# A change to a kernel

A Trainium2 kernel in Tile. Each change is traced through the code before it is run; then its result is given, and at the end why.

## The inputs

From the reference program:

~~~python
D_MODEL = 2048
BATCH = 1
SEQ = 128
DEPTH = 1
DEC_BATCH = 1
DEC_SEQ = 256
PAST_LEN = 128
GRID_W = 64
D_MIX = D_MODEL
D_HY = D_MIX // 2
HY_ORDER = 2
HY_SHORT = 3
HY_BANDS = 16
HY_EMB_DIM = 1 + 2 * HY_BANDS
HY_FILTER_HIDDEN = 64
HY_SIN_FREQ = 1.0
HY_WINDOW_SHIFT = 0.05
HY_DECAY_MIN = 3.07
HY_DECAY_MAX = 15.35
D_GDN = D_MIX - D_HY
GDN_HEADS = 8
GDN_DK = D_GDN // GDN_HEADS
GDN_DV = D_GDN // GDN_HEADS
GDN_SHORT = 3
GDN_CHUNK = 64
W_IN_COLS = 3 * D_HY + 4 * D_GDN + 4 * GDN_HEADS
D_FF = 5632
N_MOD = 9
RMS_EPS = 1e-6
POS_BASE = 10000.0
kernel_name = 'hyena_gdn_macaron_prefix_flow_step'
~~~

## The kernel

This version passes the check below. Parts that the changes do not touch are left out, as marked.

~~~python
import math
from contextlib import ExitStack
import numpy as np
import concourse.bass as bass
import concourse.tile as tile
from concourse import mybir
F32 = mybir.dt.float32
F32R = mybir.dt.float32r
BF16 = mybir.dt.bfloat16
AF = mybir.ActivationFunctionType
ALU = mybir.AluOpType
PSUM = bass.MemoryType.PSUM
DRAM = bass.MemoryType.DRAM
P = 128
D = 2048
KT = D // P
NP_ = 128
NS = 256
T = NP_ + NS
FF = 5632
NBLK = FF // 512
NMOD = 9
DH = 1024
HEADS = 8
EPS = 1e-6
GRID_W = 64
BANDS = 16
HID = 64
PE_ROWS = (0, 2, 3, 5, 7, 8, 10, 12, 13, 15)
LEVELS = (2, 4, 8, 16, 32, 64)
SEG = ((0, NP_), (NP_, T))
_IN = ["x_prompt", "x_sample", "state_gdn", "c", "c_ctx", "ada_w", "ada_b", "norm_pre", "norm_post",
# ... lines 33 to 35 left out
_OUT = [(1, NP_, D), (1, NS, D), (1, 1, 2, HEADS, 128, 128)]
def constants():
    f4 = np.float32
# ... lines 39 to 42 left out
    col = np.tile(np.arange(GRID_W, dtype=f4), rows)
# ... lines 44 to 51 left out
    ident = np.eye(P)
# ... lines 53 to 58 left out
    lv = np.zeros((P, len(LEVELS), 2, P))
    for a, s in enumerate(LEVELS):
        blk, half = i // (2 * s), (i // s) % 2
        for d in range(2):
            lv[:, a, d, :] = (blk[:, None] == blk[None, :]) & (half[:, None] == 1 - d) & (half[None, :] == d)
    one = np.zeros((P, 2, P))
    one[:, 0, :] = -1.0 * ((i[:, None] % 2 == 0) & (i[None, :] == i[:, None] + 1))
    one[:, 1, :] = -1.0 * ((i[:, None] % 2 == 1) & (i[None, :] == i[:, None] - 1))
    c["tri"] = np.concatenate([tri_f, tri_b, strict_f, strict_b], axis=1).astype(f4)
    c["lv"] = np.concatenate([one.reshape(P, -1), lv.reshape(P, -1)], axis=1).astype(f4)
    def dft(n):
        t = np.arange(n)
        f = np.arange(n)
        ang = 2.0 * math.pi * ((t[:, None] * f[None, :]) % (2 * n)) / (2 * n)
        alt = (-1.0) ** t
        im = -np.sin(ang)
        im[:, 0] = alt
        fwd = np.concatenate([np.cos(ang), im], axis=1)
        gr = np.cos(ang.T) / n
        gr[0] *= 0.5
        gi = -np.sin(ang.T) / n
        gi[0] = alt / (2 * n)
        return fwd, np.concatenate([gr, gi], axis=0)
# ... lines 82 to 86 left out
    feats, tt = [], []
# ... lines 88 to 97 left out
class Builder:
    def __init__(self, ctx, tc, ins, outs, dbg=None):
        self.ctx, self.tc, self.nc = ctx, tc, tc.nc
        self.I, self.O = ins, outs
        self.dbg = dbg or {}
        self.side, self.rate, self.credit = None, 0.0, 0.0
    def pool(self, stack, name, bufs=1, **kw):
        return stack.enter_context(self.tc.tile_pool(name=name, bufs=bufs, **kw))
    def dump(self, name, ap):
        if name in self.dbg:
            self.nc.sync.dma_start(out=self.dbg[name], in_=ap)
    def aux(self, name="aux"):
        return self.psa.tile([P, 512], F32, tag="aux", name=name)
    def acc(self):
        return self.psm.tile([P, T], F32, tag="mm", name="mm")
    def split(self, hi, lo, src):
        self.nc.scalar.copy(out=hi, in_=src)
        self.nc.vector.tensor_tensor(out=lo, in0=src, in1=hi, op=ALU.subtract)
    def unit(self, src, cols=256):
# ... lines 117 to 122 left out
        raw = self.wp.tile([P, 4, 256], F32, tag="raw", name="raw", bufs=3)
        self.nc.sync.dma_start(out=raw[:, :nk, :cols], in_=src.rearrange("(k p) n -> p k n", p=P))
        hi = self.wp.tile([P, 4, 256], F32R, tag="hi", name="hi", bufs=3)
        lo = self.wp.tile([P, 4, 256], F32R, tag="lo", name="lo", bufs=3)
        self.split(hi[:, :nk, :cols], lo[:, :nk, :cols], raw[:, :nk, :cols])
        return hi, lo
    def mm3(self, out, w, k, c, xh, xl, first, last):
        hi, lo = w
        t = self.nc.tensor
        t.matmul(out, hi[:, k, c], xh, start=first, stop=False)
        t.matmul(out, hi[:, k, c], xl, start=False, stop=False)
        t.matmul(out, lo[:, k, c], xh, start=False, stop=last)
    def proj(self, mats, xh, xl, order=(0, 1, 2, 3)):
        mats = [(m + (256,))[:3] for m in mats]
        res = [[self.acc() for _ in range(max(1, m[2] // P))] for m in mats]
        for a, kg in enumerate(order):
            us = [self.unit(w[kg * 512:kg * 512 + 512, c0:c0 + n], n) for w, c0, n in mats]
            for k in range(4):
                kk = kg * 4 + k
                for pts, u, m in zip(res, us, mats):
                    for n, pt in enumerate(pts):
                        wd = min(P, m[2])
                        self.mm3(pt[:wd], u, k, slice(n * P, n * P + wd), xh[:, kk], xl[:, kk],
                                 a == 0 and k == 0, a == len(order) - 1 and k == 3)
        return res
    def setup(self):
        nc, I = self.nc, self.I
        cst = self.cst
        base = cst.tile([P, 256], F32, name="base")
        nc.sync.dma_start(out=base, in_=I["base"])
        self.ident, self.ones = base[:, 0:P], base[:, P:2 * P]
        small = cst.tile([P, 4], F32, name="small")
# ... lines 155 to 158 left out
        self.sel = cst.tile([P, 4], F32, name="sel")
        self.pick = cst.tile([P, 2, 32], F32, name="pick")
# ... lines 161 to 166 left out
        mh = cst.tile([P, 16], F32, name="mh")
        nc.vector.memset(mh, -0.5)
        self.mhalf = mh
# ... lines 170 to 181 left out
        vec = cst.tile([P, tot], F32, name="vec")
        self.vec = {}
        o = 0
        with ExitStack() as st:
            rp = self.pool(st, "rows")
            rt = rp.tile([P, ng, P], F32, name="rt")
# ... lines 188 to 201 left out
        cs = cst.tile([P, KT, 32], F32, name="cs")
# ... lines 203 to 206 left out
        self.modT = cst.tile([P, NMOD, 2, KT], F32, name="modT")
        nc.vector.tensor_scalar(out=self.vec["gconv"], in0=self.vec["gconv"], scalar1=0.5, scalar2=None, op0=ALU.mult)
        nc.vector.tensor_scalar(out=self.vec["onorm"], in0=self.vec["onorm"], scalar1=0.5, scalar2=None, op0=ALU.mult)
    def load_x(self, x):
        nc, I = self.nc, self.I
        rows = NS // GRID_W
        with ExitStack() as st:
            pl = self.pool(st, "xl")
            po = pl.tile([P, 8 * (rows + GRID_W)], F32, tag="po", name="po")
# ... lines 216 to 218 left out
            for t in range(3):
                for hf in range(2):
                    c = slice(hf * DH, hf * DH + DH)
                    xt = pl.tile([P, DH], F32, tag="xt", name="xt", bufs=2)
# ... lines 223 to 239 left out
    def ada(self, m, pool, pe=(), acc=None):
# ... lines 241 to 244 left out
        if pe:
            pa = self.psm.tile([P, 512], F32, tag="mm", name="ada")
        if acc is not None:
            acc, extra = acc[:, :2], acc[:, 2]
        else:
            acc = pool.tile([P, 2, D], F32, tag="acc", name="acc", bufs=1)
        for kt in range(KT):
            for hf in range(2):
                if pe and (2 * kt + hf) % 6 < 2:
                    aw = extra[:, hf * DH:hf * DH + DH]
                else:
                    aw = pool.tile([P, DH], F32, tag="aw", name="aw", bufs=4 if pe else 2)
# ... lines 257 to 279 left out
        sb = pool.tile([P, 512], F32, tag="asb", name="asb", bufs=1)
        nc.scalar.copy(out=sb, in_=pa)
        pt = self.aux()
# ... lines 283 to 290 left out
    def drain_side(self):
        while self.side is not None:
            if next(self.side, self) is self:
                self.side = None
    def rms(self, pool, get, n, const, dim_tag):
        nc = self.nc
        ps = self.aux("sums")
        for i in range(n):
            sq = pool.tile([P, T], F32, tag="sq", name="sq", bufs=5)
# ... lines 300 to 302 left out
        sb = pool.tile([P, T], F32, tag="sq", name="ssb", bufs=5)
        nc.vector.tensor_copy(out=sb, in_=ps[:, :T])
        pt = self.aux("tok")
        for t in range(3):
            nc.tensor.matmul(pt[:, t:t + 1], sb[:, t * P:t * P + P], const, start=True, stop=True)
        r = pool.tile([P, 4], F32, tag="r4", name="r4", bufs=2)
# ... lines 309 to 311 left out
    def coef(self, pool, i):
        ab = pool.tile([P, 2, KT], F32, tag="ab", name="ab", bufs=2)
        g = self.vec["pre"][:, i * KT:i * KT + KT]
        for v in range(2):
            self.nc.vector.scalar_tensor_tensor(out=ab[:, v], in0=self.modT[:, 3 * i + 1, v], scalar=1.0, in1=g,
                                                op0=ALU.add, op1=ALU.mult)
        return ab
    def modulate(self, pool, i, k, ab, x, rb, hh, hl):
        nc = self.nc
        h = pool.tile([P, T], F32, tag="h", name="h", bufs=3)
        nc.vector.tensor_tensor(out=h, in0=x[:, k], in1=rb[:, :T], op=ALU.mult)
        for v, (a, b) in enumerate(SEG):
            nc.scalar.activation(out=h[:, a:b], in_=h[:, a:b], func=AF.Identity,
                                 bias=self.modT[:, 3 * i, v, k:k + 1], scale=ab[:, v, k:k + 1])
        self.split(hh[:, k], hl[:, k], h)
    def operands(self):
        return (self.big.tile([P, KT, T], F32R, tag="b24", name="hh"),
                self.big.tile([P, KT, T], F32R, tag="b24", name="hl"))
    def prenorm(self, pool, x, i):
        rb = self.rms(pool, lambda k: x[:, k], KT, self.c_d, "d")
        ab = self.coef(pool, i)
        hh, hl = self.operands()
        for k in range(KT):
            self.modulate(pool, i, k, ab, x, rb, hh, hl)
        return hh, hl
    def fold_start(self, pool, x, i, half, last=False):
        nc = self.nc
        pg = pool.tile([P, 2, KT], F32, tag="pg", name="pg", bufs=1)
# ... lines 340 to 344 left out
        if not last:
            for k in range(KT):
                sq = pool.tile([P, T], F32, tag="sq", name="sq", bufs=5)
                nc.scalar.activation(out=sq, in_=x[:, k], func=AF.Square)
                self.add_sum(3, k, sq)
    def add_sum(self, q, k, sq):
        self.nc.tensor.matmul(self.f["ps"][32 * q:32 * q + 32, :T], self.ones[:, :32], sq, start=k == 0, stop=k == KT - 1)
    def fold(self, k, y):
        nc, f = self.nc, self.f
        sq = f["pool"].tile([P, T], F32, tag="sq", name="sq", bufs=5)
# ... lines 355 to 360 left out
        xy = f["pool"].tile([P, T], F32, tag="sq", name="xy", bufs=5)
        nc.gpsimd.tensor_tensor(out=xy, in0=y, in1=f["x"][:, k], op=ALU.mult)
        sy = f["pool"].tile([P, T], F32, tag="sq", name="sy", bufs=5)
        nc.scalar.activation(out=sy, in_=y, func=AF.Square)
        return sums + [(1, k, xy), (2, k, sy)]
    def spread(self, r):
        rb = self.aux("rb")
        for t in range(3):
            self.nc.tensor.matmul(rb[:, t * P:t * P + P], r[:, t:t + 1].to_broadcast([P, P]), self.ident, start=True, stop=True)
        return rb
    def fold_end(self):
        nc, f = self.nc, self.f
        tt, ts, st = nc.vector.tensor_tensor, nc.vector.tensor_scalar, nc.vector.scalar_tensor_tensor
        n = 32 if f["last"] else P
        sb = f["pool"].tile([P, T], F32, tag="sq", name="ssb", bufs=5)
        nc.vector.tensor_copy(out=sb[:n], in_=f["ps"][:n, :T])
        pt = self.aux("tok")
# ... lines 378 to 380 left out
        r = f["pool"].tile([P, 3, 3], F32, tag="r3", name="r3", bufs=1)
        r1, r2, s = r[:, 0], r[:, 1], r[:, 2]
        ts(out=s, in0=m[:, :, 0], scalar1=EPS, scalar2=None, op0=ALU.add)
# ... lines 384 to 386 left out
        tt(out=s, in0=m[:, :, 2], in1=r1, op=ALU.mult)
        st(out=s, in0=m[:, :, 1], scalar=2.0, in1=s, op0=ALU.mult, op1=ALU.add)
        tt(out=s, in0=s, in1=r1, op=ALU.mult)
        st(out=s, in0=s, scalar=EPS, in1=m[:, :, 3], op0=ALU.add, op1=ALU.add)
        nc.gpsimd.tensor_tensor(out=r2, in0=s, in1=self.mhalf[:, :3], op=ALU.pow)
        return r1, r2
    def bridge(self, pool, x, y, i):
        nc = self.nc
        ab = self.coef(pool, i)
        r1, r2 = self.fold_end()
        b1, b2 = self.spread(r1), self.spread(r2)
        hh, hl = self.operands()
        for k in range(KT):
            w = pool.tile([P, T], F32, tag="h", name="w", bufs=3)
            nc.vector.tensor_tensor(out=w, in0=y[:, k], in1=b1[:, :T], op=ALU.mult)
            nc.gpsimd.tensor_tensor(out=x[:, k], in0=x[:, k], in1=w, op=ALU.add)
            self.modulate(pool, i, k, ab, x, b2, hh, hl)
        return hh, hl
    def ffn(self, l, x, hh, hl, last=False):
        nc = self.nc
        wg, wu, wd = (self.I[n][0, l] for n in ("ffn_wg", "ffn_wu", "ffn_wd"))
        yacc = self.big.tile([P, KT, T], F32, tag="b24", name="yacc")
        def up_gate(j):
            gh = self.gp.tile([P, 4, T], F32R, tag="gh", name="gh", bufs=2)
            gl = self.gp.tile([P, 4, T], F32R, tag="gl", name="gl", bufs=2)
            for pp in range(2):
# ... lines 413 to 418 left out
                for n in range(2):
                    i = pp * 2 + n
                    sg = self.gp.tile([P, T], F32, tag="sg", name="sg", bufs=2)
                    nc.scalar.activation(out=sg, in_=pg[n], func=AF.Silu)
                    gt = self.gp.tile([P, T], F32, tag="gt", name="gt", bufs=2)
# ... lines 424 to 461 left out
    def emit_start(self, x):
        nc = self.nc
        self.xt = self.big.tile([P, 3, D], F32, tag="b24", name="xt")
        self.yt = self.big.tile([P, 3, D], F32, tag="b24", name="yt")
        for k in range(KT):
            self.by_token(self.xt, k, x[:, k])
    def by_token(self, dst, k, src):
        pt = self.aux()
        for t in range(3):
            self.nc.tensor.transpose(pt[:, t * P:t * P + P], src[:, t * P:t * P + P], self.ident)
        self.nc.scalar.copy(out=dst[:, :, k * P:k * P + P], in_=pt[:, :T].rearrange("p (t f) -> p t f", t=3))
    def emit(self, k, y):
        self.by_token(self.yt, k, y)
    def emit_end(self):
        nc = self.nc
        r1, _ = self.fold_end()
        for t in range(3):
            dst = self.O[0][0] if t == 0 else self.O[1][0, (t - 1) * P:t * P]
            for hf in range(2):
                c = slice(hf * DH, hf * DH + DH)
                nc.vector.scalar_tensor_tensor(out=self.xt[:, t, c], in0=self.yt[:, t, c], scalar=r1[:, t:t + 1],
                                               in1=self.xt[:, t, c], op0=ALU.mult, op1=ALU.add)
                nc.sync.dma_start(out=dst[:, c], in_=self.xt[:, t, c])
    def sine(self, pool, out, x, bias):
        nc = self.nc
        n = x.shape[0]
        a = pool.tile([P, T], F32, tag="sin", name="sa", bufs=2)
        k = pool.tile([P, T], F32, tag="sin", name="sk", bufs=2)
# ... lines 490 to 502 left out
    def filters(self, pool):
        nc, I = self.nc, self.I
        cst = self.cst
        fe = pool.tile([P, T], F32, tag="sin", name="fe", bufs=2)
        nc.sync.dma_start(out=fe[:1 + 2 * BANDS], in_=I["feats"])
        wm = pool.tile([HID, 2 * HID + 2], F32, tag="wm", name="wm")
# ... lines 509 to 512 left out
        tn = pool.tile([P, 3], F32, tag="tn", name="tn")
        nc.sync.dma_start(out=tn, in_=I["tneg"])
        fwd = pool.tile([P, 10 * P], F32, tag="fwd", name="fwd")
        nc.sync.dma_start(out=fwd, in_=I["fwd"])
        fp, fs = fwd[:, :2 * P], fwd[:, 2 * P:].rearrange("p (k f) -> p k f", k=2)
        w3 = self.big.tile([P, 6 * DH], F32, tag="b24", name="w3")
# ... lines 519 to 522 left out
        h1 = pool.tile([HID, T], F32, tag="h1", name="h1")
        h2 = pool.tile([HID, T], F32, tag="h2", name="h2")
# ... lines 525 to 530 left out
        self.nrm = cst.tile([P, 2, 2, 8], F32, name="nrm")
        self.ny = self.dram.tile([2, 2, DH], F32, name="ny")
        self.spec = self.dram.tile([2, 4, P, 3, 2, 256], F32, name="spec")
        hsd2 = self.big.tile([P, 2, 2, 3, 512], F32, tag="b24", name="hsd")
        for o in range(2):
            pn = self.psm.tile([P, 512], F32, tag="mm", name="pn")
            for half in range(2):
                cs = slice(half * 512, half * 512 + 512)
                hsd = hsd2[:, half]
                ab = pool.tile([P, 3, 512], F32, tag="fab", name="fab", bufs=1)
                for t in range(3):
                    win = pool.tile([P, 512], F32, tag="win", name="win", bufs=2)
                    nc.scalar.activation(out=win, in_=dec[:, o, cs], func=AF.Exp, scale=tn[:, t:t + 1])
                    hf = []
                    for d in range(2):
# ... lines 546 to 548 left out
                        h = pool.tile([P, 512], F32, tag=f"fh{d}", name="fh", bufs=1)
# ... lines 550 to 565 left out
                for slot in range(3):
                    ev = pool.tile([P, 2, 512], F32, tag="fev", name="fev", bufs=2)
# ... lines 568 to 581 left out
                for gi, ks in enumerate(((0,), (1, 2))):
# ... lines 583 to 586 left out
                    er = pool.tile([1, 512], F32, tag="er", name="er", bufs=1)
# ... lines 588 to 590 left out
    def conv3(self, u, pt, w):
        nc = self.nc
        nc.scalar.activation(out=u, in_=pt, func=AF.Identity, scale=w(1))
        for a, b in SEG:
            nc.vector.scalar_tensor_tensor(out=u[:, a + 1:b], in0=pt[:, a:b - 1], scalar=w(0), in1=u[:, a + 1:b],
                                           op0=ALU.mult, op1=ALU.add)
            nc.vector.scalar_tensor_tensor(out=u[:, a:b - 1], in0=pt[:, a + 1:b], scalar=w(2), in1=u[:, a:b - 1],
                                           op0=ALU.mult, op1=ALU.add)
    def gates(self, pl, pt):
        nc, I = self.nc, self.I
        sb = pl.tile([32, T], F32, tag="gsb", name="gsb")
# ... lines 602 to 606 left out
        prm = pl.tile([P, 2, 2, HEADS], F32, tag="gprm", name="gprm")
# ... lines 608 to 610 left out
        mk = lambda nm: pl.tile([P, 2, 3, HEADS], F32, tag=nm, name=nm)
        x, e, s, s2, g, beta = (mk(n) for n in ("gx", "ge", "gs", "gs2", "gg", "gbeta"))
        tt, ts, st = nc.vector.tensor_tensor, nc.vector.tensor_scalar, nc.vector.scalar_tensor_tensor
# ... lines 614 to 617 left out
        ts(out=beta, in0=beta, scalar1=1.0, scalar2=None, op0=ALU.add)
        nc.vector.reciprocal(out=beta, in_=beta)
        nc.scalar.activation(out=e, in_=x, func=AF.Abs)
        ts(out=e, in0=e, scalar1=80.0, scalar2=None, op0=ALU.min)
        nc.scalar.activation(out=e, in_=e, func=AF.Exp, scale=-1.0)
        ts(out=s, in0=e, scalar1=2.0, scalar2=None, op0=ALU.add)
        nc.vector.reciprocal(out=s, in_=s)
        tt(out=s, in0=s, in1=e, op=ALU.mult)
        tt(out=s2, in0=s, in1=s, op=ALU.mult)
        ts(out=e, in0=s2, scalar1=2.0 / 17.0, scalar2=2.0 / 15.0, op0=ALU.mult, op1=ALU.add)
# ... lines 628 to 630 left out
        tt(out=e, in0=e, in1=s, op=ALU.mult)
        st(out=g, in0=x, scalar=0.0, in1=e, op0=ALU.max, op1=ALU.add)
# ... lines 633 to 644 left out
        tt(out=flat(ekd), in0=pc[:, 48:96], in1=flat(cp), op=ALU.subtract)
        nc.scalar.activation(out=flat(egc), in_=pc[:, 0:48], func=AF.Exp)
        nc.scalar.activation(out=flat(egl), in_=pc[:, 48:96], func=AF.Exp)
        nc.scalar.activation(out=ekd, in_=ekd, func=AF.Exp)
        negc = mk("negc")
        ts(out=negc, in0=egc, scalar1=-1.0, scalar2=None, op0=ALU.mult)
        self.gd = dict(g=g, beta=beta, egc=egc, egl=egl, ekd=ekd, negc=negc)
    def gdn_pair(self, pl, p, hh, hl, ymix):
        nc, I = self.nc, self.I
        tt, ts, st = nc.vector.tensor_tensor, nc.vector.tensor_scalar, nc.vector.scalar_tensor_tensor
        mm = nc.tensor.matmul
        win = I["w_in"][0]
        gcv = self.vec["gconv"]
        if p == 0:
            self.gbuf = self.big.tile([P, 2, 8, T], F32, tag="b24", name="gbuf")
        gb = self.gbuf[:, p % 2]
        qkv = gb[:, 0:4].rearrange("p (i h) t -> p i h t", i=2)
        ktok = gb[:, 4:6].rearrange("p a (b k) -> p (a b) k", k=P).rearrange("p (t h) k -> p t h k", t=3)
        vtok = gb[:, 6:8].rearrange("p a (b k) -> p (a b) k", k=P).rearrange("p (t h) k -> p t h k", t=3)
        vT = pl.tile([P, 2, T], F32, tag="vT", name="vT", bufs=1)
        for i in range(3):
            pts, = self.proj([(win, 3 * DH + i * DH + p * 256)], hh, hl)
            for n in range(2):
# ... lines 668 to 670 left out
                th = pl.tile([P, T], F32, tag="th", name="th", bufs=2)
# ... lines 672 to 674 left out
        for i in range(2):
            for n in range(2):
                sq = pl.tile([P, T], F32, tag="th", name="gsq", bufs=2)
# ... lines 678 to 686 left out
        nk = pl.tile([P, 2, 3, 2], F32, tag="nk", name="nk", bufs=2)
        rk = pl.tile([P, 2, 3, 2], F32, tag="rk", name="rk", bufs=2)
        fl = lambda a: a.rearrange("p i t h -> p (i t h)")
        ts(out=fl(nk), in0=pn[:, :12], scalar1=EPS, scalar2=None, op0=ALU.add)
        nc.gpsimd.tensor_tensor(out=fl(rk), in0=fl(nk), in1=self.mhalf[:, :12], op=ALU.pow)
        tt(out=nk, in0=nk, in1=rk, op=ALU.mult)
        sqk = nk[:, 1]
        hs = slice(2 * p, 2 * p + 2)
        g = {k: v[:, :, :, hs] for k, v in self.gd.items()}
        sc = pl.tile([P, 3, 2, 3, 2], F32, tag="sc", name="sc", bufs=2)
        cj, bk, kd_s = sc[:, 0], sc[:, 1], sc[:, 2]
# ... lines 698 to 701 left out
        for i, dst in ((1, ktok), (2, vtok)):
            for n in range(2):
                pt = self.aux()
                for t in range(3):
                    nc.tensor.transpose(pt[:, t * P:t * P + P], (qkv[:, 1, n] if i == 1 else vT[:, n])[:, t * P:t * P + P],
                                        self.ident)
                src = pt[:, :T].rearrange("p (t k) -> p t k", t=3)
                if i == 1:
                    nc.scalar.copy(out=dst[:, :, n], in_=src)
                else:
                    tt(out=dst[:, :, n], in0=src, in1=sqk[:, :, n:n + 1].to_broadcast([P, 3, P]), op=ALU.mult)
        dts, att = [], []
        for t in range(3):
            tok = slice(t * P, t * P + P)
            dt, at_ = self.gdn_inverse(pl, t, tok, qkv, g, cj, rk)
            dts.append(dt)
            att.append(at_)
        def vnew(t_of, rhs):
            pv = self.aux("pv")
            for d in range(2):
                for h in range(2):
                    u = d * 2 + h
                    mm(pv[:, u * P:u * P + P], dts[t_of(d)][:, u], rhs(d, h), start=True, stop=True)
            vn = pl.tile([P, 4, P], F32, tag="vn", name="vn", bufs=2)
            for d in range(2):
                tt(out=vn[:, 2 * d:2 * d + 2], in0=pv[:, d * 256:d * 256 + 256].rearrange("p (h v) -> p h v", h=2),
                   in1=bk[:, d, t_of(d)].unsqueeze(2).to_broadcast([P, 2, P]), op=ALU.mult)
            return vn
        def state(t_of, vn, old):
            kd = pl.tile([P, 4, P], F32, tag="kd", name="kd", bufs=1)
            for d in range(2):
                tt(out=kd[:, 2 * d:2 * d + 2], in0=ktok[:, t_of(d)],
                   in1=kd_s[:, d, t_of(d)].unsqueeze(2).to_broadcast([P, 2, P]), op=ALU.mult)
            pS = self.aux("pS")
            for u in range(4):
                mm(pS[:, u * P:u * P + P], kd[:, u], vn[:, u], start=True, stop=True)
            S = pl.tile([P, 4, P], F32, tag="S", name="S", bufs=2)
            if old is None:
                nc.scalar.copy(out=S, in_=pS.rearrange("p (u v) -> p u v", u=4))
            else:
                for d in range(2):
                    for h in range(2):
                        u = d * 2 + h
                        st(out=S[:, u], in0=old[:, u], scalar=g["egl"][:, d, t_of(d), h:h + 1], in1=pS[:, u * P:u * P + P],
                           op0=ALU.mult, op1=ALU.add)
            return S
        osum = pl.tile([P, 3, 2, P], F32, tag="osum", name="osum", bufs=1)
# ... lines 749 to 751 left out
        for h in range(2):
            for d in range(2):
                mm(po[:, h * P:h * P + P], att[0][:, d * 2 + h], vn[:, d * 2 + h], start=d == 0, stop=d == 1)
        nc.scalar.copy(out=osum[:, 0], in_=po[:, :256].rearrange("p (h v) -> p h v", h=2))
        S = state(z0, vn, None)
        for d in range(2):
            nc.sync.dma_start(out=self.O[2][0, 0, d, hs].rearrange("h k v -> k h v"), in_=S[:, 2 * d:2 * d + 2])
        S = pl.tile([P, 4, P], F32, tag="S", name="S", bufs=2)
        for d in range(2):
            nc.sync.dma_start(out=S[:, 2 * d:2 * d + 2], in_=I["state_gdn"][0, 0, d, hs].rearrange("h k v -> k h v"))
        for step in range(2):
            t_of = lambda d: 1 + (step if d == 0 else 1 - step)
            pk, pq = self.aux("pk"), self.aux("pq")
            for d in range(2):
# ... lines 766 to 770 left out
            v2 = pl.tile([P, 4, P], F32, tag="kd", name="v2", bufs=1)
            qs = pl.tile([P, 4, P], F32, tag="qs", name="qs", bufs=1)
# ... lines 773 to 783 left out
            for d in range(2):
                os_ = osum[:, t_of(d)]
                pod = po[:, d * 256:d * 256 + 256].rearrange("p (h v) -> p h v", h=2)
                if step == 0:
                    tt(out=os_, in0=pod, in1=qs[:, 2 * d:2 * d + 2], op=ALU.add)
                else:
                    tt(out=qs[:, 2 * d:2 * d + 2], in0=pod, in1=qs[:, 2 * d:2 * d + 2], op=ALU.add)
                    tt(out=os_, in0=os_, in1=qs[:, 2 * d:2 * d + 2], op=ALU.add)
            if step == 0:
                S = state(t_of, vn, S)
        ss = pl.tile([P, 3, 3, 2], F32, tag="ss", name="ss", bufs=2)
        rq, ssum, fac = ss[:, 0], ss[:, 1], ss[:, 2]
        ts(out=rq, in0=rk[:, 0], scalar1=P ** -0.5, scalar2=None, op0=ALU.mult)
        for t in range(3):
            for h in range(2):
                junk = pl.tile([P, P], F32, tag="junk", name="junk", bufs=1)
                nc.scalar.activation(out=junk, in_=osum[:, t, h], func=AF.Square, accum_out=ssum[:, t, h:h + 1])
        tt(out=fac, in0=rq, in1=rq, op=ALU.mult)
        tt(out=fac, in0=fac, in1=ssum, op=ALU.mult)
        ts(out=fac, in0=fac, scalar1=1.0 / P, scalar2=EPS, op0=ALU.mult, op1=ALU.add)
        f6 = lambda a: a.rearrange("p t h -> p (t h)")
        nc.gpsimd.tensor_tensor(out=f6(fac), in0=f6(fac), in1=self.mhalf[:, :6], op=ALU.pow)
        tt(out=fac, in0=fac, in1=rq, op=ALU.mult)
        tt(out=osum, in0=osum, in1=fac.unsqueeze(3).to_broadcast([P, 3, 2, P]), op=ALU.mult)
        for h in range(2):
            pt = self.aux()
            for t in range(3):
                nc.tensor.transpose(pt[:, t * P:t * P + P], osum[:, t, h], self.ident)
            nc.scalar.activation(out=ymix[:, 8 + 2 * p + h], in_=pt[:, :T], func=AF.Identity, scale=self.vec["onorm"])
    def gdn_gate(self, pl, p, hh, hl, ymix):
        nc = self.nc
        z, = self.proj([(self.I["w_in"][0], 6 * DH + p * 256)], hh, hl)
        for n in range(2):
            zs = pl.tile([P, T], F32, tag="th", name="zs", bufs=2)
            nc.scalar.activation(out=zs, in_=z[n], func=AF.Tanh, scale=0.5)
            nc.vector.scalar_tensor_tensor(out=zs, in0=zs, scalar=1.0, in1=z[n], op0=ALU.add, op1=ALU.mult)
            y = ymix[:, 8 + 2 * p + n]
            nc.vector.tensor_tensor(out=y, in0=y, in1=zs, op=ALU.mult)
    def gdn_inverse(self, pl, t, tok, qkv, g, cj, rk):
        nc = self.nc
        mm = nc.tensor.matmul
        tt, ts, st = nc.vector.tensor_tensor, nc.vector.tensor_scalar, nc.vector.scalar_tensor_tensor
        pe = self.aux("pe")
        gm = pl.tile([P, 4, P], F32, tag="gm", name="gm", bufs=1)
        for d in range(2):
            for h in range(2):
                u = d * 2 + h
                ts(out=gm[:, u], in0=self.strict[d], scalar1=g["g"][:, d, t, h:h + 1], scalar2=None, op0=ALU.mult)
                mm(pe[:, u * P:u * P + P], gm[:, u], self.tri[d], start=True, stop=True)
        et = pl.tile([P, 4, P], F32, tag="et", name="et", bufs=1)
        nc.scalar.activation(out=et, in_=pe.rearrange("p (u i) -> p u i", u=4), func=AF.Exp)
        for d in range(2):
            sgn = 1 if d == 0 else -1
            nc.gpsimd.affine_select(out=et[:, 2 * d:2 * d + 2], in_=et[:, 2 * d:2 * d + 2], pattern=[[0, 2], [sgn, P]],
                                    compare_op=ALU.is_ge, fill=0.0, base=0, channel_multiplier=-sgn)
        pg = self.aux("pg")
        for h in range(2):
            mm(pg[:, h * 256:h * 256 + 256], qkv[:, 1, h, tok], qkv[:, 0:2, h, tok], start=True, stop=True)
        at = pl.tile([P, 4, P], F32, tag="at", name="at", bufs=2)
        att = pl.tile([P, 4, P], F32, tag="att", name="att", bufs=4)
        for d in range(2):
            for h in range(2):
                u = d * 2 + h
                st(out=at[:, u], in0=pg[:, h * 256 + P:h * 256 + 256], scalar=cj[:, d, t, h:h + 1], in1=et[:, u],
                   op0=ALU.mult, op1=ALU.mult)
                st(out=att[:, u], in0=pg[:, h * 256:h * 256 + P], scalar=rk[:, 1, t, h:h + 1], in1=et[:, u],
                   op0=ALU.mult, op1=ALU.mult)
        dt = pl.tile([P, 4, P], F32, tag="dt", name="dt", bufs=4)
        dm = pl.tile([P, 4, P], F32, tag="dm", name="dm", bufs=2)
        for d in range(2):
            us = slice(2 * d, 2 * d + 2)
            tt(out=dt[:, us], in0=at[:, us], in1=self.one[:, d:d + 1].to_broadcast([P, 2, P]), op=ALU.mult)
        tt(out=dt, in0=dt, in1=self.ident.unsqueeze(1).to_broadcast([P, 4, P]), op=ALU.add)
        pb = self.aux("pb")
        p3 = pb.rearrange("p (u i) -> p u i", u=4)
        def flip(dst, src):
            for u in range(4):
                nc.tensor.transpose(p3[:, u], src[:, u], self.ident)
            nc.scalar.copy(out=dst, in_=p3)
        flip(dm, dt)
        for a, s in enumerate(LEVELS):
            for u in range(4):
                mm(p3[:, u], at[:, u], dm[:, u], start=True, stop=True)
            zc = pl.tile([P, 4, P], F32, tag="zc", name="zc", bufs=2)
            tt(out=zc.rearrange("p (d h) i -> p d h i", d=2), in0=p3.rearrange("p (d h) i -> p d h i", d=2),
               in1=self.lv[:, a].unsqueeze(2).to_broadcast([P, 2, 2, P]), op=ALU.mult)
            if a + 1 < len(LEVELS):
                for u in range(4):
                    mm(p3[:, u], dt[:, u], zc[:, u], start=True, stop=True)
                tt(out=dm, in0=dm, in1=p3, op=ALU.subtract)
                flip(dt, dm)
            else:
                for u in range(4):
                    mm(p3[:, u], zc[:, u], dt[:, u], start=True, stop=True)
                tt(out=dt, in0=dt, in1=p3, op=ALU.subtract)
        return dt, att
    def long_conv(self, pl, u, o, q):
        nc = self.nc
        mm = nc.tensor.matmul
        tt, st = nc.vector.tensor_tensor, nc.vector.scalar_tensor_tensor
        sp = pl.tile([P, 3, 2, 256], F32, tag="sp", name="sp", bufs=1)
        nc.sync.dma_start(out=sp, in_=self.spec[o, q])
        ny = pl.tile([1, 2, 256], F32, tag="ny", name="ny", bufs=2)
        nc.sync.dma_start(out=ny, in_=self.ny[o:o + 1, :, q * 256:q * 256 + 256])
        tok = pl.tile([P, 3, 256], F32, tag="tok", name="tok", bufs=2)
# ... lines 889 to 908 left out
        w = pl.tile([P, 3, 256], F32, tag="w", name="w", bufs=1)
        for slot in range(3):
# ... lines 911 to 913 left out
            w2 = pl.tile([P, 256], F32, tag="w2", name="w2", bufs=2)
# ... lines 915 to 920 left out
        for d in range(2):
# ... lines 922 to 924 left out
            for e in range(2):
                mm(py[:, 0:P], yf[:, 2, e, ds_], self.gp_[:, e], start=e == 0, stop=e == 1)
            for n, (e, f) in enumerate(((0, 0), (0, 1), (1, 0), (1, 1))):
                mm(py[:, P:T], yf[:, f, e, ds_], self.gs[:, e * 2 + f], start=n == 0, stop=n == 3)
            nc.scalar.activation(out=u[:, d], in_=u[:, d], func=AF.Identity, scale=hb[:, o * 8 + c:o * 8 + c + 1])
            for v, (a, b) in enumerate(SEG):
                st(out=u[:, d, a:b], in0=py[:, a:b], scalar=self.nrm[:, o, v, c:c + 1], in1=u[:, d, a:b],
                   op0=ALU.mult, op1=ALU.add)
    def hyena(self, pl, gt, hh, hl, ymix):
        nc = self.nc
        win = self.I["w_in"][0]
        hcv = self.vec["hconv"]
        cv = pl.tile([P, 20 * P], F32, tag="cv", name="cv")
        nc.sync.dma_start(out=cv[:, :10 * P], in_=self.I["fwd"])
        nc.sync.dma_start(out=cv[:, 10 * P:], in_=self.I["inv"])
        self.fp, self.fs = cv[:, :2 * P], cv[:, 2 * P:10 * P].rearrange("p (k f) -> p k f", k=2)
        self.gp_ = cv[:, 10 * P:12 * P].rearrange("p (e t) -> p e t", e=2)
        self.gs = cv[:, 12 * P:].rearrange("p (f t) -> p f t", f=4)
        self.hbuf = self.big.tile([P, 2, 2, 3, 2, 256], F32, tag="b24", name="hbuf")
        self.turn = 0
        cur = {}
        def part(i, q, pts=None):
            if pts is None:
                pts, = self.proj([(win, i * DH + q * 256)], hh, hl)
            u = pl.tile([P, 2, T], F32, tag=f"hx{min(i, 1)}", name="hx", bufs=3)
            for n in range(2):
                c = i * 8 + q * 2 + n
                self.conv3(u[:, n], pts[n], lambda j: hcv[:, j * 24 + c:j * 24 + c + 1])
                if i:
                    out = u[:, n] if i == 1 else ymix[:, q * 2 + n]
                    nc.vector.tensor_tensor(out=out, in0=u[:, n], in1=cur[q][:, n], op=ALU.mult)
            if i < 2:
                self.long_conv(pl, u, i, q)
                cur[q] = u
        ab, v0, v1 = self.proj([(win, 7 * DH, 32), (win, 0), (win, 256)], hh, hl)
        part(0, 0, v0)
        part(0, 1, v1)
        self.gates(gt, ab[0])
        for i, q in ((1, 0), (0, 2), (1, 1), (2, 0), (0, 3), (1, 2), (2, 1), (1, 3), (2, 2), (2, 3)):
            part(i, q)
        rb = self.rms(pl, lambda k: ymix[:, k], 8, self.c_dh, "dh")
        hn = self.vec["hnorm"]
        for k in range(8):
            nc.vector.scalar_tensor_tensor(out=ymix[:, k], in0=ymix[:, k], scalar=hn[:, k:k + 1], in1=rb[:, :T],
                                           op0=ALU.mult, op1=ALU.mult)
    def run(self):
        nc, tc, ctx, I = self.nc, self.tc, self.ctx, self.I
        self.cst = self.pool(ctx, "cst")
        self.wp = self.pool(ctx, "wp")
        self.dram = self.pool(ctx, "dram", space=DRAM)
        self.big = self.pool(ctx, "big", bufs=4)
        x = self.big.tile([P, KT, T], F32, tag="b24", name="x")
        xd = self.dram.tile([P, KT, T], F32, name="xd")
        y = None
        gst = ExitStack()
        with ExitStack() as st:
            self.psm = self.pool(st, "psm0", bufs=5, space=PSUM)
            self.psa = self.pool(st, "psa0", bufs=3, space=PSUM)
            with ExitStack() as s2:
# ... lines 984 to 989 left out
                with ExitStack():
                    acc = self.big.tile([P, 3, D], F32, tag="b24", name="acc0")
# ... lines 992 to 997 left out
            with ExitStack() as s2:
                self.gp = self.pool(s2, "ffn1")
                ap = self.pool(s2, "ada1")
                def rest():
                    for m in range(2, NMOD - 1):
                        yield from self.ada(m, ap)
                hh, hl = self.prenorm(self.gp, x, 0)
                self.dump("hh", hh)
                self.side, self.rate, self.credit = rest(), 32.0 * 6 / 250.0, 0.0
                y = self.ffn(0, x, hh, hl)
                self.rate = 0.0
                self.dump("y1", y)
                hh, hl = self.bridge(self.gp, x, y, 1)
                self.dump("x1", x)
                nc.sync.dma_start(out=xd, in_=x)
            gt = self.pool(gst, "gtab")
            tab = gt.tile([P, 4 * P], F32, name="tab")
            nc.sync.dma_start(out=tab, in_=I["tri"])
            self.tri = [tab[:, 0:P], tab[:, P:2 * P]]
            self.strict = [tab[:, 2 * P:3 * P], tab[:, 3 * P:4 * P]]
            nl = len(LEVELS) + 1
            lv = gt.tile([P, nl, 2, P], BF16, name="lv")
            with ExitStack() as s2:
                lf = self.pool(s2, "lf").tile([P, nl, 2, P], F32, name="lf")
                nc.sync.dma_start(out=lf, in_=I["lv"].rearrange("p (a d c) -> p a d c", a=nl, d=2))
                nc.gpsimd.tensor_copy(out=lv, in_=lf)
            self.one, self.lv = lv[:, 0], lv[:, 1:]
            ymix = self.big.tile([P, KT, T], F32, tag="b24", name="ymix")
            with ExitStack() as s2:
                self.hyena(self.pool(s2, "hy"), gt, hh, hl, ymix)
            self.dump("yhy", ymix[:, :8])
        with ExitStack() as st:
            self.psm = self.pool(st, "psm2", bufs=4, space=PSUM)
            self.psa = self.pool(st, "psa2", bufs=4, space=PSUM)
            with ExitStack() as s2:
                s2.enter_context(gst)
                pl = self.pool(s2, "gdn")
                for p in range(HEADS // 2):
                    self.gdn_pair(pl, p, hh, hl, ymix)
                for p in range(HEADS // 2):
                    self.gdn_gate(pl, p, hh, hl, ymix)
                self.dump("ymix", ymix)
                yh = self.big.tile([P, KT, T], F32R, tag="b24", name="yh")
                yl = self.big.tile([P, KT, T], F32R, tag="b24", name="yl")
                for k in range(KT):
                    self.split(yh[:, k], yl[:, k], ymix[:, k])
                first = self.proj([(I["w_out"][0], 0)], yh, yl)
            self.gp = self.pool(st, "ffn2")
            yo = self.big.tile([P, KT, T], F32, tag="b24", name="yo")
            x = self.big.tile([P, KT, T], F32, tag="b24", name="x")
            nc.sync.dma_start(out=x, in_=xd)
            self.fold_start(self.gp, x, 1, 1.0)
            for pr in range(8):
# ... lines 1051 to 1062 left out
def program(tc, ins, outs, dbg=None):
    with ExitStack() as ctx:
        Builder(ctx, tc, ins, outs, dbg).run()
def kernel(**inputs):
# ... lines 1067 to 1072 left out
    for name, a in given.items():
        a = np.ascontiguousarray(a)
        arrays[f"in_{name}_dram"] = a
        ins[name] = nc.dram_tensor(f"in_{name}_dram", a.shape, mybir.dt.from_np(a.dtype), kind="ExternalInput").ap()
    for i, shape in enumerate(_OUT):
        outs.append(nc.dram_tensor(f"out_{i}_dram", shape, F32, kind="ExternalOutput").ap())
    with tile.TileContext(nc) as tc:
        program(tc, ins, outs)
    r = run_bass_kernel_spmd(nc, [arrays], core_ids=[0])
    return tuple(r.results[0][f"out_{i}_dram"] for i in range(len(_OUT)))
TC_ARGS=dict(schedule_with_timeline_sim=True)
~~~

## The check

Each version is built for the chip and then run in the instruction-level simulator with its race detector on. The run must end, and the outputs must be finite and agree with the reference within bounds. A version can fail by a data race, a semaphore race, a deadlock, NaN or inf, wrong values, a read of memory that it has not written, or a refusal by the build. The simulator fills memory that was never written with NaN and refuses most reads of bytes that still belong to an earlier tile. Tile gives a tile its slot at its first write; tiles of one tag take their slots in the order in which the code first writes them, while other ready work may be reordered; a deadlock over slots is found when the kernel is built. The race detector takes semaphore waits and drains, with what follows from them, as order. Queue order serves between TensorE's matmuls and transposes, except in the row-tile case below; on another engine it does not order a compute instruction's write after an earlier compute instruction's read, whatever the distance. It also counts as data races, when nothing orders them, two engines on one PSUM bank and 32-partition quadrant, reads included; two matmuls from different row tiles of one tiling mode into one bank and quadrant; and two Pool instructions in which different Q7 cores both read or both write the same 16 partitions, the cores being counted from each operand's start partition. A wait on an engine's compute instruction covers its earlier compute instructions. Most reads of SBUF or PSUM bytes last written under another tensor's name are refused, padding included.

## Change 1, to the kernel above

~~~diff
--- before.py
+++ after.py
@@ -1,5 +1,7 @@
+import itertools
 import math
 from contextlib import ExitStack
+import ml_dtypes
 import numpy as np
 import concourse.bass as bass
 import concourse.tile as tile
@@ -65,7 +67,7 @@
     one[:, 0, :] = -1.0 * ((i[:, None] % 2 == 0) & (i[None, :] == i[:, None] + 1))
     one[:, 1, :] = -1.0 * ((i[:, None] % 2 == 1) & (i[None, :] == i[:, None] - 1))
     c["tri"] = np.concatenate([tri_f, tri_b, strict_f, strict_b], axis=1).astype(f4)
-    c["lv"] = np.concatenate([one.reshape(P, -1), lv.reshape(P, -1)], axis=1).astype(f4)
+    c["lv"] = np.concatenate([one.reshape(P, -1), lv.reshape(P, -1)], axis=1).astype(ml_dtypes.bfloat16)
     def dft(n):
         t = np.arange(n)
         f = np.arange(n)
@@ -649,7 +651,7 @@
         negc = mk("negc")
         ts(out=negc, in0=egc, scalar1=-1.0, scalar2=None, op0=ALU.mult)
         self.gd = dict(g=g, beta=beta, egc=egc, egl=egl, ekd=ekd, negc=negc)
-    def gdn_pair(self, pl, p, hh, hl, ymix):
+    def gdn_pair(self, pl, p, hh, hl):
         nc, I = self.nc, self.I
         tt, ts, st = nc.vector.tensor_tensor, nc.vector.tensor_scalar, nc.vector.scalar_tensor_tensor
         mm = nc.tensor.matmul
@@ -710,6 +712,13 @@
                     nc.scalar.copy(out=dst[:, :, n], in_=src)
                 else:
                     tt(out=dst[:, :, n], in0=src, in1=sqk[:, :, n:n + 1].to_broadcast([P, 3, P]), op=ALU.mult)
+        return dict(p=p, qkv=qkv, ktok=ktok, vtok=vtok, g=g, cj=cj, bk=bk, kd_s=kd_s, rk=rk, hs=hs)
+    def gdn_scan(self, pl, c, ymix):
+        nc, I = self.nc, self.I
+        tt, ts, st = nc.vector.tensor_tensor, nc.vector.tensor_scalar, nc.vector.scalar_tensor_tensor
+        mm = nc.tensor.matmul
+        p, qkv, ktok, vtok, g, cj, bk, kd_s, rk, hs = (
+            c[k] for k in ("p", "qkv", "ktok", "vtok", "g", "cj", "bk", "kd_s", "rk", "hs"))
         dts, att = [], []
         for t in range(3):
             tok = slice(t * P, t * P + P)
@@ -755,10 +764,10 @@
         nc.scalar.copy(out=osum[:, 0], in_=po[:, :256].rearrange("p (h v) -> p h v", h=2))
         S = state(z0, vn, None)
         for d in range(2):
-            nc.sync.dma_start(out=self.O[2][0, 0, d, hs].rearrange("h k v -> k h v"), in_=S[:, 2 * d:2 * d + 2])
+            nc.gpsimd.dma_start(out=self.O[2][0, 0, d, hs].rearrange("h k v -> k h v"), in_=S[:, 2 * d:2 * d + 2])
         S = pl.tile([P, 4, P], F32, tag="S", name="S", bufs=2)
         for d in range(2):
-            nc.sync.dma_start(out=S[:, 2 * d:2 * d + 2], in_=I["state_gdn"][0, 0, d, hs].rearrange("h k v -> k h v"))
+            nc.gpsimd.dma_start(out=S[:, 2 * d:2 * d + 2], in_=I["state_gdn"][0, 0, d, hs].rearrange("h k v -> k h v"))
         for step in range(2):
             t_of = lambda d: 1 + (step if d == 0 else 1 - step)
             pk, pq = self.aux("pk"), self.aux("pq")
@@ -791,34 +800,35 @@
                     tt(out=os_, in0=os_, in1=qs[:, 2 * d:2 * d + 2], op=ALU.add)
             if step == 0:
                 S = state(t_of, vn, S)
-        ss = pl.tile([P, 3, 3, 2], F32, tag="ss", name="ss", bufs=2)
-        rq, ssum, fac = ss[:, 0], ss[:, 1], ss[:, 2]
-        ts(out=rq, in0=rk[:, 0], scalar1=P ** -0.5, scalar2=None, op0=ALU.mult)
-        for t in range(3):
+        def finish():
+            ss = pl.tile([P, 3, 3, 2], F32, tag="ss", name="ss", bufs=2)
+            rq, ssum, fac = ss[:, 0], ss[:, 1], ss[:, 2]
+            ts(out=rq, in0=rk[:, 0], scalar1=P ** -0.5, scalar2=None, op0=ALU.mult)
+            for t in range(3):
+                for h in range(2):
+                    junk = pl.tile([P, P], F32, tag="junk", name="junk", bufs=1)
+                    nc.scalar.activation(out=junk, in_=osum[:, t, h], func=AF.Square, accum_out=ssum[:, t, h:h + 1])
+            tt(out=fac, in0=rq, in1=rq, op=ALU.mult)
+            tt(out=fac, in0=fac, in1=ssum, op=ALU.mult)
+            ts(out=fac, in0=fac, scalar1=1.0 / P, scalar2=EPS, op0=ALU.mult, op1=ALU.add)
+            f6 = lambda a: a.rearrange("p t h -> p (t h)")
+            nc.gpsimd.tensor_tensor(out=f6(fac), in0=f6(fac), in1=self.mhalf[:, :6], op=ALU.pow)
+            tt(out=fac, in0=fac, in1=rq, op=ALU.mult)
+            tt(out=osum, in0=osum, in1=fac.unsqueeze(3).to_broadcast([P, 3, 2, P]), op=ALU.mult)
             for h in range(2):
-                junk = pl.tile([P, P], F32, tag="junk", name="junk", bufs=1)
-                nc.scalar.activation(out=junk, in_=osum[:, t, h], func=AF.Square, accum_out=ssum[:, t, h:h + 1])
-        tt(out=fac, in0=rq, in1=rq, op=ALU.mult)
-        tt(out=fac, in0=fac, in1=ssum, op=ALU.mult)
-        ts(out=fac, in0=fac, scalar1=1.0 / P, scalar2=EPS, op0=ALU.mult, op1=ALU.add)
-        f6 = lambda a: a.rearrange("p t h -> p (t h)")
-        nc.gpsimd.tensor_tensor(out=f6(fac), in0=f6(fac), in1=self.mhalf[:, :6], op=ALU.pow)
-        tt(out=fac, in0=fac, in1=rq, op=ALU.mult)
-        tt(out=osum, in0=osum, in1=fac.unsqueeze(3).to_broadcast([P, 3, 2, P]), op=ALU.mult)
-        for h in range(2):
-            pt = self.aux()
-            for t in range(3):
-                nc.tensor.transpose(pt[:, t * P:t * P + P], osum[:, t, h], self.ident)
-            nc.scalar.activation(out=ymix[:, 8 + 2 * p + h], in_=pt[:, :T], func=AF.Identity, scale=self.vec["onorm"])
+                pt = self.aux()
+                for t in range(3):
+                    nc.tensor.transpose(pt[:, t * P:t * P + P], osum[:, t, h], self.ident)
+                y = ymix[:, 2 * p + h]
+                st(out=y, in0=pt[:, :T], scalar=self.vec["onorm"], in1=y, op0=ALU.mult, op1=ALU.mult)
+        return finish
     def gdn_gate(self, pl, p, hh, hl, ymix):
         nc = self.nc
         z, = self.proj([(self.I["w_in"][0], 6 * DH + p * 256)], hh, hl)
         for n in range(2):
             zs = pl.tile([P, T], F32, tag="th", name="zs", bufs=2)
             nc.scalar.activation(out=zs, in_=z[n], func=AF.Tanh, scale=0.5)
-            nc.vector.scalar_tensor_tensor(out=zs, in0=zs, scalar=1.0, in1=z[n], op0=ALU.add, op1=ALU.mult)
-            y = ymix[:, 8 + 2 * p + n]
-            nc.vector.tensor_tensor(out=y, in0=y, in1=zs, op=ALU.mult)
+            nc.vector.scalar_tensor_tensor(out=ymix[:, 2 * p + n], in0=zs, scalar=1.0, in1=z[n], op0=ALU.add, op1=ALU.mult)
     def gdn_inverse(self, pl, t, tok, qkv, g, cj, rk):
         nc = self.nc
         mm = nc.tensor.matmul
@@ -839,8 +849,7 @@
         pg = self.aux("pg")
         for h in range(2):
             mm(pg[:, h * 256:h * 256 + 256], qkv[:, 1, h, tok], qkv[:, 0:2, h, tok], start=True, stop=True)
-        at = pl.tile([P, 4, P], F32, tag="at", name="at", bufs=2)
-        att = pl.tile([P, 4, P], F32, tag="att", name="att", bufs=4)
+        at, att = self.ring["at"](), self.ring["att"]()
         for d in range(2):
             for h in range(2):
                 u = d * 2 + h
@@ -848,8 +857,7 @@
                    op0=ALU.mult, op1=ALU.mult)
                 st(out=att[:, u], in0=pg[:, h * 256:h * 256 + P], scalar=rk[:, 1, t, h:h + 1], in1=et[:, u],
                    op0=ALU.mult, op1=ALU.mult)
-        dt = pl.tile([P, 4, P], F32, tag="dt", name="dt", bufs=4)
-        dm = pl.tile([P, 4, P], F32, tag="dm", name="dm", bufs=2)
+        dt, dm = self.ring["dt"](), self.ring["dm"]()
         for d in range(2):
             us = slice(2 * d, 2 * d + 2)
             tt(out=dt[:, us], in0=at[:, us], in1=self.one[:, d:d + 1].to_broadcast([P, 2, P]), op=ALU.mult)
@@ -864,7 +872,7 @@
         for a, s in enumerate(LEVELS):
             for u in range(4):
                 mm(p3[:, u], at[:, u], dm[:, u], start=True, stop=True)
-            zc = pl.tile([P, 4, P], F32, tag="zc", name="zc", bufs=2)
+            zc = self.ring["zc"]()
             tt(out=zc.rearrange("p (d h) i -> p d h i", d=2), in0=p3.rearrange("p (d h) i -> p d h i", d=2),
                in1=self.lv[:, a].unsqueeze(2).to_broadcast([P, 2, 2, P]), op=ALU.mult)
             if a + 1 < len(LEVELS):
@@ -930,7 +938,7 @@
             for v, (a, b) in enumerate(SEG):
                 st(out=u[:, d, a:b], in0=py[:, a:b], scalar=self.nrm[:, o, v, c:c + 1], in1=u[:, d, a:b],
                    op0=ALU.mult, op1=ALU.add)
-    def hyena(self, pl, gt, hh, hl, ymix):
+    def hyena(self, pl, gt, hh, hl, ymix, x, xd):
         nc = self.nc
         win = self.I["w_in"][0]
         hcv = self.vec["hconv"]
@@ -940,6 +948,8 @@
         self.fp, self.fs = cv[:, :2 * P], cv[:, 2 * P:10 * P].rearrange("p (k f) -> p k f", k=2)
         self.gp_ = cv[:, 10 * P:12 * P].rearrange("p (e t) -> p e t", e=2)
         self.gs = cv[:, 12 * P:].rearrange("p (f t) -> p f t", f=4)
+        for k in range(KT):
+            nc.gpsimd.dma_start(out=xd[:, k], in_=x[:, k])
         self.hbuf = self.big.tile([P, 2, 2, 3, 2, 256], F32, tag="b24", name="hbuf")
         self.turn = 0
         cur = {}
@@ -1009,7 +1019,6 @@
                 self.dump("y1", y)
                 hh, hl = self.bridge(self.gp, x, y, 1)
                 self.dump("x1", x)
-                nc.sync.dma_start(out=xd, in_=x)
             gt = self.pool(gst, "gtab")
             tab = gt.tile([P, 4 * P], F32, name="tab")
             nc.sync.dma_start(out=tab, in_=I["tri"])
@@ -1017,30 +1026,48 @@
             self.strict = [tab[:, 2 * P:3 * P], tab[:, 3 * P:4 * P]]
             nl = len(LEVELS) + 1
             lv = gt.tile([P, nl, 2, P], BF16, name="lv")
-            with ExitStack() as s2:
-                lf = self.pool(s2, "lf").tile([P, nl, 2, P], F32, name="lf")
-                nc.sync.dma_start(out=lf, in_=I["lv"].rearrange("p (a d c) -> p a d c", a=nl, d=2))
-                nc.gpsimd.tensor_copy(out=lv, in_=lf)
+            nc.sync.dma_start(out=lv, in_=I["lv"].rearrange("p (a d c) -> p a d c", a=nl, d=2))
             self.one, self.lv = lv[:, 0], lv[:, 1:]
             ymix = self.big.tile([P, KT, T], F32, tag="b24", name="ymix")
             with ExitStack() as s2:
-                self.hyena(self.pool(s2, "hy"), gt, hh, hl, ymix)
+                self.hyena(self.pool(s2, "hy"), gt, hh, hl, ymix, x, xd)
             self.dump("yhy", ymix[:, :8])
+            yd = self.dram.tile([P, 8, T], F32, name="yd")
+            for k in range(8):
+                nc.gpsimd.dma_start(out=yd[:, k], in_=ymix[:, k])
         with ExitStack() as st:
             self.psm = self.pool(st, "psm2", bufs=4, space=PSUM)
             self.psa = self.pool(st, "psa2", bufs=4, space=PSUM)
             with ExitStack() as s2:
                 s2.enter_context(gst)
                 pl = self.pool(s2, "gdn")
-                for p in range(HEADS // 2):
-                    self.gdn_pair(pl, p, hh, hl, ymix)
-                for p in range(HEADS // 2):
-                    self.gdn_gate(pl, p, hh, hl, ymix)
-                self.dump("ymix", ymix)
+                yg = self.big.tile([P, KT, T], F32, tag="b24", name="yg")
+                more = yg[:, 8:].rearrange("p a (b c) -> p (a b) c", c=P).rearrange("p (n u) c -> p n u c", u=4)
+                self.ring = {}
+                for i, (nm, n, extra) in enumerate((("at", 2, 1), ("dm", 2, 1), ("dt", 4, 2), ("att", 4, 2), ("zc", 3, 0))):
+                    own = pl.tile([P, n, 4, P], F32, tag=nm, name=nm)
+                    o = (0, 1, 2, 4, 6)[i]
+                    self.ring[nm] = itertools.cycle([own[:, j] for j in range(n)] + [more[:, o + j] for j in range(extra)]).__next__
+                npair, late = HEADS // 2, 1
+                ends = []
+                for p in range(npair):
+                    c = self.gdn_pair(pl, p, hh, hl)
+                    if p < npair - late:
+                        self.gdn_gate(pl, p, hh, hl, yg)
+                        self.gdn_scan(pl, c, yg)()
+                    else:
+                        ends.append((p, self.gdn_scan(pl, c, yg)))
+                for p, end in ends:
+                    self.gdn_gate(pl, p, hh, hl, yg)
+                    end()
                 yh = self.big.tile([P, KT, T], F32R, tag="b24", name="yh")
                 yl = self.big.tile([P, KT, T], F32R, tag="b24", name="yl")
-                for k in range(KT):
-                    self.split(yh[:, k], yl[:, k], ymix[:, k])
+                for k in range(8):
+                    y = self.gbuf[:, 0, k]
+                    nc.sync.dma_start(out=y, in_=yd[:, k])
+                    self.split(yh[:, k], yl[:, k], y)
+                for k in range(8):
+                    self.split(yh[:, 8 + k], yl[:, 8 + k], yg[:, k])
                 first = self.proj([(I["w_out"][0], 0)], yh, yl)
             self.gp = self.pool(st, "ffn2")
             yo = self.big.tile([P, KT, T], F32, tag="b24", name="yo")
@@ -1080,4 +1107,3 @@
         program(tc, ins, outs)
     r = run_bass_kernel_spmd(nc, [arrays], core_ids=[0])
     return tuple(r.results[0][f"out_{i}_dram"] for i in range(len(_OUT)))
-TC_ARGS=dict(schedule_with_timeline_sim=True)
~~~

### Trace

**Step 1. The hunks, in order.**
- The imports gain `itertools` and `ml_dtypes`. Constant `lv` becomes bf16 in DRAM.
- `gdn_pair` loses `ymix`, ends with a dict, and the rest becomes `gdn_scan(pl, c, ymix)`.
- The state store and state load move from `nc.sync` to `nc.gpsimd`.
- The tail becomes the closure `finish`, which multiplies into row `2 * p + h`.
- `gdn_gate` now writes row `2 * p + n` instead of multiplying into row `8 + 2p + n`.
- `at`, `att`, `dt`, `dm` and `zc` come from `self.ring`.
- `hyena` stores `x` into `xd` as 16 Pool-queue DMAs; the single sync DMA goes.
- `lf` and its Pool copy go; `lv` is loaded directly.
- New DRAM tile `yd`; new `b24` tile `yg`; rings partly inside `yg[:, 8:]`; gates interleaved; the hyena half is reloaded through `gbuf[:, 0]`.
- `TC_ARGS` goes.

**Step 2. The bf16 constant.** Is the load a cast, which only the Pool queue may do? The tile is `lv = gt.tile([P, nl, 2, P], BF16`, and the array's dtype passes through `mybir.dt.from_np(a.dtype)`, so both sides are bf16 and the sync queue may carry it. Values are -1, 0 and 1, exact in bf16. The width is 2·128 + 6·2·128 = 1792 = 7·2·128, matching `a=nl, d=2`. Parts of `kernel` and `constants` are left out; no printed line changes the dtype again. The removed Pool copy was the only reader of `lf`, and the readers of `self.one` and `self.lv` now depend on the DMA.

**Step 3. `b24` slots around hyena.** There are four slots. After `bridge` they hold `x`, `y`, `hh`, `hl`. `bridge` reads `y` last, so one slot frees. Does the later store of `x` block `hbuf`? The 16 stores precede `self.hbuf` in code, and their data waits are only for `bridge`'s writes of `x`. In printed use `ymix` is first written by stage 2, after `hbuf` is used by stage 0 (`long_conv` is partly left out). Two tiles need the slots of `y` and `x`, and both free without needing either new tile. No cycle arises. For k = 0, 7 and 15, `xd[:, k]` is [128, 384] on both sides; the 16 slices cover `xd`. The later `dma_start(out=x, in_=xd)` reads a tracked DRAM tile, so it waits for all 16 completions, not for queue order.

**Step 4. `b24` slots around the delta rule.** After hyena: `hh`, `hl`, `hbuf`, `ymix`. The eight `yd[:, k]` stores read `ymix[:, k]` for k = 0..7, all written by `hyena` and rescaled in place after `rms`. Rows 8..15 are never written now; are they read? Neither the stores nor the final loop touches them. `gbuf` is first written in `gdn_pair(0)`, and `yg` first in `gdn_gate(0)`; they take the slots of `hbuf` and `ymix`. `yh` and `yl` need two more: `hh` and `hl` free after the proj of `gdn_gate(3)`, which comes before `yh` in code and needs no `yh`. `yo` and `x` then take `gbuf` and `yg` once the splits end. The chain has no loop.

**Step 5. Ring geometry.** `yg[:, 8:]` is [128, 8, 384], which becomes [128, 24, 128] and then [128, 6, 4, 128]. Offsets: `at` 0, `dm` 1, `dt` 2–3, `att` 4–5; `zc` has none. The highest index is 5, in bounds, and nothing overlaps. Entries are [128, 4, 128], the old shape. The gates and `finish` use rows 0..7 only: p = 0 gives 0–1, p = 3 gives 6–7.

**Step 6. Ring lifetimes.** Twelve calls of `gdn_inverse` occur. `dt` has six entries: p = 0 takes 0,1,2; p = 1 takes 3,4,5 (4 and 5 lie in `yg`); p = 2 returns to 0. The scan of one pair needs three `dt` and three `att`, all distinct. `at` has three: t = 0,1,2. `zc` has three for six levels. On reuse, does anything order a new write after old reads? These are slices of live tiles, and Tile records write-after-read dependencies from access history. Is an entry read before it is written? `at` and `att` are filled for u = 0..3 over 128 columns, `dt` by both halves, `dm` by `flip`, `zc` by one whole product. No stale `ymix` byte in the slot is reached.

**Step 7. The scan's names.** `p, qkv, ktok, vtok, g, cj, bk, kd_s, rk, hs` are unpacked, and `tt`, `ts`, `st`, `mm` are redefined. Every printed name in the scan is among these, a local, a parameter, or a module-level or built-in name. Lines 749–751, 766–770 and 773–783 are left out, `z0` among their definitions; nothing is guessed about them.

**Step 8. The gate product.** Formerly y = osum·fac·onorm, then y·(tanh+1)·z. For p = 0..2 the gate writes `ymix[:, 2 * p + n]` first and `finish` multiplies; for p = 3 the scan runs, then the gate, then `end()`. Row 6 is therefore written before `in1=y` reads it. `onorm` still carries its 0.5. Operands: the gate has `zs` in SBUF and `z[n]` in PSUM; `finish` has `pt` in PSUM and `y` in SBUF. The PSUM page of the Trainium skill permits a VectorE instruction one PSUM tensor input; each has one, and writes fp32 to SBUF.

**Step 9. Held tiles across the delayed gate.** For p = 3, `osum` (bufs=1) and `rk` (bufs=2) stay live through `gdn_gate(3)`, which only takes `zs` from `th` and two of four `mm` banks. No later pair asks for `osum`. `ss`, `junk` and `pt` are allocated inside `finish`, after the gate. PSUM `aux` is requested in a sequence without nested extra holds, so no slot cycle appears.

**Step 10. Pool-queue DMAs.** The state store reads `S`, written by ACT in `state`; the load writes the second `S` slot. Sizes match on both sides, fp32 to fp32. A shared DMA queue is no substitute for a wait where one DMA reads what an earlier one writes, as the DMA page of the Trainium skill warns; the ordering here comes from Tile's semaphores on each tile.

**Step 11. The final reload.** `y = self.gbuf[:, 0, k]` is overwritten by DMA from `yd`. Half 0 was last used by p = 2, whose `qkv`, `ktok` and `vtok` reads precede in code, so the write waits on them. For k = 0, 3 and 7 the slice is [128, 384], and `split` reads it under the name `gbuf`, after the DMA. Does the channel order survive? Hyena rows go to `yh[:, 0..7]` and `yg` rows to 8..15, equal to the old `8 + 2p + h`.

**Step 12. Space.** Ten kibibytes of rings in `zc` are not added: `zc` goes from 2 to 3 entries, +2 KiB; the others keep their sizes. Cst, gates and other pieces are partly left out, so the total cannot be formed; the growth is small. A first phrase there misstates it: the ten never existed, and the growth is 2 KiB alone.

**Step 13. `TC_ARGS`.** Dropping it may change the schedule. The printed dependencies hold on any order that Tile permits, and slots follow first writes; `kernel` itself opens `TileContext(nc)` without it.

**Step 14. Forecast.** No fault was found. The riskiest new access is the rings inside `yg[:, 8:]`, closed by offsets (0, 1, 2, 4, 6) within six entries and by full writes before reads; next is the reuse of `gbuf[:, 0]`, closed by p = 2 being its last user. Remaining doubt lies in unseen scan lines and SBUF space. The version is expected to pass.

Verdict before the run: it passes the check (chance of passing: 83 in 100).

### Result

The version passed the check.

## Why change 1 passed

A near version read memory that it had not written, or went out of bounds:

~~~text
RuntimeError: Attempt to read data for sbuf tensor yg_13507 (id: 1637) accessed memory that's potentially conflicting with
  - ymix_11067 (line 1029, 
~~~

From that version to this one (the hunks that bear on the fault; one other is left out):

~~~diff
--- before.py
+++ after.py
@@ -801,24 +801,26 @@
             if step == 0:
                 S = state(t_of, vn, S)
-        ss = pl.tile([P, 3, 3, 2], F32, tag="ss", name="ss", bufs=2)
-        rq, ssum, fac = ss[:, 0], ss[:, 1], ss[:, 2]
-        ts(out=rq, in0=rk[:, 0], scalar1=P ** -0.5, scalar2=None, op0=ALU.mult)
-        for t in range(3):
+        def finish():
+            ss = pl.tile([P, 3, 3, 2], F32, tag="ss", name="ss", bufs=2)
+            rq, ssum, fac = ss[:, 0], ss[:, 1], ss[:, 2]
+            ts(out=rq, in0=rk[:, 0], scalar1=P ** -0.5, scalar2=None, op0=ALU.mult)
+            for t in range(3):
+                for h in range(2):
+                    junk = pl.tile([P, P], F32, tag="junk", name="junk", bufs=1)
+                    nc.scalar.activation(out=junk, in_=osum[:, t, h], func=AF.Square, accum_out=ssum[:, t, h:h + 1])
+            tt(out=fac, in0=rq, in1=rq, op=ALU.mult)
+            tt(out=fac, in0=fac, in1=ssum, op=ALU.mult)
+            ts(out=fac, in0=fac, scalar1=1.0 / P, scalar2=EPS, op0=ALU.mult, op1=ALU.add)
+            f6 = lambda a: a.rearrange("p t h -> p (t h)")
+            nc.gpsimd.tensor_tensor(out=f6(fac), in0=f6(fac), in1=self.mhalf[:, :6], op=ALU.pow)
+            tt(out=fac, in0=fac, in1=rq, op=ALU.mult)
+            tt(out=osum, in0=osum, in1=fac.unsqueeze(3).to_broadcast([P, 3, 2, P]), op=ALU.mult)
             for h in range(2):
-                junk = pl.tile([P, P], F32, tag="junk", name="junk", bufs=1)
-                nc.scalar.activation(out=junk, in_=osum[:, t, h], func=AF.Square, accum_out=ssum[:, t, h:h + 1])
-        tt(out=fac, in0=rq, in1=rq, op=ALU.mult)
-        tt(out=fac, in0=fac, in1=ssum, op=ALU.mult)
-        ts(out=fac, in0=fac, scalar1=1.0 / P, scalar2=EPS, op0=ALU.mult, op1=ALU.add)
-        f6 = lambda a: a.rearrange("p t h -> p (t h)")
-        nc.gpsimd.tensor_tensor(out=f6(fac), in0=f6(fac), in1=self.mhalf[:, :6], op=ALU.pow)
-        tt(out=fac, in0=fac, in1=rq, op=ALU.mult)
-        tt(out=osum, in0=osum, in1=fac.unsqueeze(3).to_broadcast([P, 3, 2, P]), op=ALU.mult)
-        for h in range(2):
-            pt = self.aux()
-            for t in range(3):
-                nc.tensor.transpose(pt[:, t * P:t * P + P], osum[:, t, h], self.ident)
-            y = ymix[:, 2 * p + h]
-            st(out=y, in0=pt[:, :T], scalar=self.vec["onorm"], in1=y, op0=ALU.mult, op1=ALU.mult)
+                pt = self.aux()
+                for t in range(3):
+                    nc.tensor.transpose(pt[:, t * P:t * P + P], osum[:, t, h], self.ident)
+                y = ymix[:, 2 * p + h]
+                st(out=y, in0=pt[:, :T], scalar=self.vec["onorm"], in1=y, op0=ALU.mult, op1=ALU.mult)
+        return finish
     def gdn_gate(self, pl, p, hh, hl, ymix):
         nc = self.nc
@@ -1047,12 +1049,16 @@
                     o = (0, 1, 2, 4, 6)[i]
                     self.ring[nm] = itertools.cycle([own[:, j] for j in range(n)] + [more[:, o + j] for j in range(extra)]).__next__
-                npair = HEADS // 2
+                npair, late = HEADS // 2, 1
+                ends = []
                 for p in range(npair):
                     c = self.gdn_pair(pl, p, hh, hl)
-                    if p < npair - 1:
+                    if p < npair - late:
                         self.gdn_gate(pl, p, hh, hl, yg)
-                    self.gdn_scan(pl, c, yg)
-                    if p == npair - 1:
-                        self.gdn_gate(pl, p, hh, hl, yg)
+                        self.gdn_scan(pl, c, yg)()
+                    else:
+                        ends.append((p, self.gdn_scan(pl, c, yg)))
+                for p, end in ends:
+                    self.gdn_gate(pl, p, hh, hl, yg)
+                    end()
                 yh = self.big.tile([P, KT, T], F32R, tag="b24", name="yh")
                 yl = self.big.tile([P, KT, T], F32R, tag="b24", name="yl")
~~~

The gate row of `yg` must be written before the scan's tail multiplies into it. `gdn_gate` only writes: `out=ymix[:, 2 * p + n]`. The tail reads and writes: `st(out=y, in0=pt[:, :T], ..., in1=y`, with `y = ymix[:, 2 * p + h]`. For p = 0, 1, 2 the gate runs first in both versions. For p = 3 the near version called `self.gdn_scan(pl, c, yg)` with the tail inside it, and `gdn_gate` only afterwards. Rows 6 and 7 of `yg` were therefore read unwritten. `yg` sits in a `b24` slot that `ymix` held, and the message names exactly that pair: a read of `yg` conflicting with `ymix`. The reading instruction is not named; likely it is that `in1=y`.

The passing version returns `finish`, queues it in `ends`, and runs `self.gdn_gate(pl, p, hh, hl, yg)` before `end()`. The rule, that most reads of bytes last written under another tensor's name are refused, comes from the stated check, and the message shows it for this read.

In the near order the later gate would also overwrite the product in rows 6 and 7, losing that pair's scan result; not run.

On a chip. No chip run of this version is shown, and a pass in the simulator leaves that open.

The trace in hindsight. Step 8 decided it: "Row 6 is therefore written before `in1=y` reads it". The near run failed at just that order.

Step 9 is false in "only takes `zs` from `th` and two of four `mm` banks": `proj` also calls `self.unit` for each of four groups, taking `raw`, `hi` and `lo` from `wp`. Its claim about `aux` holds rests partly on left-out scan lines, as does step 3 on `long_conv`.

Step 14 ranks the rings and `gbuf[:, 0]` as the riskiest accesses; the near run broke at the gate rows instead.

The pass settles the doubts about SBUF space, the unseen scan lines and the dropped `TC_ARGS` for this build and simulator only.

To carry over. When an in-place product is split so that one routine writes a row and another multiplies into it, check for every loop index, the last one's special branch included, that the plain write comes first, especially where the new tile reuses another tile's slot.
